# A change to a kernel

A Trainium2 kernel in raw Bass. Each change is traced through the code before it is run; then its result is given, and at the end why.

## The inputs

From the reference program:

~~~python
D_MODEL = 1024
BATCH = 1
SEQ = 256
DEPTH = 2
N_MEM = 256
D_MIX = D_MODEL
NSA_HEADS = 8
NSA_KV_HEADS = 2
NSA_GROUP = NSA_HEADS // NSA_KV_HEADS
HEAD_DIM = 64
D_NSA = NSA_HEADS * HEAD_DIM
D_KV = NSA_KV_HEADS * HEAD_DIM
ROT_DIM = HEAD_DIM // 4
ROPE_THETA = 500000.0
CMP_BLOCK = 32
CMP_STRIDE = 16
CMP_HIDDEN = 256
SEL_BLOCK = 64
SEL_TOPN = 16
WINDOW = 512
Q_BLOCK = 128
D_CONV = D_MIX // 4
CONV_WIDTH = 31
D_POOL = D_MIX // 4
POOL_WINDOWS = (2, 4, 8, 16)
POOL_GROUP = D_POOL // len(POOL_WINDOWS)
IN_SPLITS = (D_NSA,) + (D_KV,) * 6 + (3 * NSA_HEADS, D_CONV, D_CONV, D_POOL)
IN_OFFSETS = tuple(int(v) for v in np.cumsum(IN_SPLITS)[:-1])
D_IN = sum(IN_SPLITS)
XA_HEADS = 4
XA_HEAD_DIM = D_MODEL // XA_HEADS
PEER_HEADS = 8
PEER_KEYS = 128
PEER_EXPERTS = PEER_KEYS ** 2
PEER_QDIM = 256
PEER_HALF = PEER_QDIM // 2
PEER_TOPK = 16
TOKEN_CHUNK = 128
EPS = 1e-6
NEG = -1e30
FORCE = 1e4
kernel_name = 'hymba_style_nsa_conv_pool_peer_block'
~~~

The reference program's inputs, by name, type and shape:

~~~text
x: float32 [1, 256, 1024]
mem: float32 [1, 256, 1024]
positions: int32 [1, 256]
norm_mix_g: float32 [2, 1024]
w_in: float32 [2, 1024, 2072]
cmp_pe: float32 [2, 2, 32, 64]
cmp_w1: float32 [2, 2, 2048, 256]
cmp_w2: float32 [2, 2, 256, 64]
conv_w: float32 [2, 31, 256]
conv_b: float32 [2, 256]
conv_ln_g: float32 [2, 256]
conv_ln_b: float32 [2, 256]
conv_pw_w: float32 [2, 256, 256]
conv_pw_b: float32 [2, 256]
pool_w: float32 [2, 4, 64, 64]
pool_scale: float32 [2, 256]
w_out: float32 [2, 1024, 1024]
norm_xa_g: float32 [2, 1024]
norm_mem_g: float32 [2, 1024]
xa_wq: float32 [2, 1024, 1024]
xa_wkv: float32 [2, 1024, 2048]
xa_wo: float32 [2, 1024, 1024]
norm_ffn_g: float32 [2, 1024]
peer_wq: float32 [2, 1024, 2048]
peer_subkeys: float32 [2, 2, 128, 128]
peer_u: float32 [2, 16384, 1024]
peer_v: float32 [2, 16384, 1024]
final_g: float32 [1024]
~~~

## The kernel

This version passes the check below. Parts that the changes do not touch are left out, as marked.

~~~python
from contextlib import ExitStack
import math
import numpy as np
import concourse.bass as bass
from concourse import mybir
F32 = mybir.dt.float32
I32 = mybir.dt.int32
U32 = mybir.dt.uint32
ALU = mybir.AluOpType
ACT = mybir.ActivationFunctionType
AX = mybir.AxisListType
P = 128
D = 1024
KC = D // P
TILES = 2
S = TILES * P
DEPTH = 2
STAGES = DEPTH * TILES
N_MEM = 256
HEADS, KV_HEADS, HD = 8, 2, 64
CMP_BLOCK, CMP_STRIDE, CMP_HIDDEN = 32, 16, 256
N_CMP = (S - CMP_BLOCK) // CMP_STRIDE + 1
NC = 16
# ... lines 24 to 27 left out
PH, PK, TOPK = 8, 128, 16
EXPERTS = PK * PK
PAIRS = PH * TOPK
EPS = 1e-6
NEG = -1e30
# ... lines 33 to 41 stand in the diff
ZC = {"q": 0, "kc": 512, "vc": 640, "ks": 768, "vs": 896, "kw": 1024, "vw": 1152, "pool": 1280}
ZW = 1536
SMALL = {}
# ... lines 45 to 82 left out
PLAN = ["rank1", "rank_pairs1", "look_up1", "gates1", "rank2", "mix_norm", "zq", "ab", "rank_pairs2", "gates2",
# ... lines 84 to 90 left out
MEM_PLAN = ["rank1", "mix_norm", "ab", "rank_pairs1", "gates1", "look_up1", "rank2", "conv_in", "rank_pairs2",
            "conv0", "conv1", "zq", "look_up2", "gates2", "zk1", "conv2", "zk2", "rope", "rank3", "turn_kv",
# ... lines 93 to 99 stand in the diff
FIRST_PLAN = ["mix_norm", "rope_tables", "ab", "conv_in", "zq", "mem_norm", "conv0", "zk1", "conv1", "mem_gain",
              "zk2", "rope", "turn_kv", "cmp_in", "branch_gates", "cmp_hidden", "cmp_hidden_turn", "cmp_kv",
              "sel_scores", "conv2", "mem_kv0", "sel_turn", "mem_kv1", "conv3", "cmp_scores", "conv_norm",
              "mem_kv2", "cmp_probs", "mem_kv3", "win_scores", "mem_kv4", "cmp_out", "conv_act", "sel_out",
              "win_turn", "mem_kv5", "conv_silu", "win_out", "small_branches", "mix_turn", "wo0", "wo1",
              "keep_warm_xa", "xa_norm", "xq0", "xq1", "xa_scores", "mem_kv6", "xa_turn", "mem_kv7", "xa_out", "xo0",
              "xo1", "keep_warm_ffn", "ffn_norm", "pq0", "sub_scores0", "rank0", "rank_pairs0", "look_up0", "pq1",
# ... lines 107 to 128 stand in the diff
TURN_PARTS.append(2 * math.pi - sum(TURN_PARTS))
ROUNDER = 1.5 * 2 ** 23
SIGNALS = [
# ... lines 132 to 135 left out
    "x_mixed", "x_attended", "norm_var", "norm_rstd", "xs_max", "xs_probs", "experts_ranked", "mem_gained",
    "rope_reduced", "zeroed", "routed",
    "scalar_step", "norm_squares", "norm_std", "x_normed", "z_copied", "gate_exp", "b_exp", "q_turned",
# ... lines 139 to 146 stand in the diff
    with ExitStack() as ctx:
        def sb(name, shape, dt=F32):
# ... lines 149 to 160 stand in the diff
        area2 = sb("area2", [P, 2048])
        area3 = sb("area3", [P, 2048])
# ... lines 163 to 173 left out
        conv = sb("conv", [P, 2, P])
        conv_u = sb("conv_u", [P, 2, P])
# ... lines 176 to 182 stand in the diff
        roots = sb("roots", [P, 3])
        ident_kind = sb("ident_kind", [P, 2, 32])
        fixed = sb("fixed", [P, HEADS + TOPK + HALF + 2 * KC])
        head_mask, iota16, freqs = fixed[:, 0:8], fixed[:, 8:24], fixed[:, 24:32]
        gain_mem = fixed[:, 32:48]
        pos = sb("pos", [P, TILES], I32)
        cos_t = sb("cos_t", [P, TILES * 20 * HALF])
        sin_t = sb("sin_t", [P, TILES * 20 * HALF])
# ... lines 191 to 202 stand in the diff
        top_p = sb("top_p", [P, PH, TOPK], U32)
        h_ps = psum("h_ps", [P, D])
# ... lines 205 to 208 left out
        x_probs = area1[:, 0:XH * N_MEM].rearrange("p (h k) -> p h k", h=XH)
        half_s = area1[:, :].rearrange("p (j n) -> p j n", j=16)
# ... lines 211 to 219 stand in the diff
        o_sum, o_one = area3[:, 1024:1536], area3[:, 1536:2048]
        junk = h_t[:, :, :].rearrange("p c t -> p (c t)")
# ... lines 222 to 229 stand in the diff
        drained = [ctx.enter_context(nc.semaphore(f"bank_drained{j}")) for j in range(BANKS)]
# ... lines 231 to 238 left out
        def stage(dense, experts, mem_layer=None, first=False, last=False):
            plan = LAST_PLAN if last else FIRST_PLAN if first else PLAN if mem_layer is None else MEM_PLAN
            turns = {} if first else LAST_TURNS if last else TURNS if mem_layer is None else MEM_TURNS
# ... lines 242 to 246 left out
            slot = {n: i for i, n in enumerate(blocks)}
# ... lines 248 to 259 stand in the diff
                eng.wait_ge(filled[at[job] % BANKS], at[job] // BANKS + 1)
            def wait_drained(eng, job):
                eng.wait_ge(drained[at[job] % BANKS], at[job] // BANKS + 1)
# ... lines 263 to 266 left out
            class Steps:
                def __init__(self, eng, sem):
                    self.eng, self.sem, self.n = eng, sem, 0
# ... lines 270 to 272 left out
                def settle(self, back=0):
                    if self.n - back > 0:
                        self.eng.wait_ge(self.sem, self.n - back)
# ... lines 276 to 304 stand in the diff
                    def load_tile_consts():
                        sp.dma_start(tcon[:, :], a["tile_consts"][bass.ds(tile, 1), :, :].rearrange(
                            "a p n -> (a p) n")).then_inc(sems["tile_consts_loaded"], 16)
                    if first:
                        sp.dma_start(xs[:, 0:D], a["x"][:, 0, :]).then_inc(sems["x_loaded"], 16)
                        sp.dma_start(ident[:, :], a["ident"]).then_inc(sems["ident_loaded"], 16)
# ... lines 311 to 315 left out
                    def load_gain(source):
                        if experts is not None:
                            sp.wait_ge(sems["h_taken"], 1)
                        sp.dma_start(h_ffn[:, :], source).then_inc(sems["ffn_gain_loaded"], 16)
# ... lines 320 to 325 stand in the diff
                                         "a p n -> (a p) n")).then_inc(w_landed[i % RING], 16)
                        if i == 1:
                            if first:
                                load_tile_consts()
                                sp.dma_start(fixed[:, :], a["fixed"]).then_inc(sems["fixed_loaded"], 16)
                                sp.dma_start(pos[:, :], a["positions"]).then_inc(sems["fixed_loaded"], 16)
                                sp.dma_start(mem_raw, a["mem"]).then_inc(sems["mem_loaded"], 16)
                                sp.dma_start(xs[:, D:2 * D], a["x"][:, 1, :]).then_inc(sems["x_later_loaded"], 16)
                            load_gain(a["ffn_gain"][bass.ds(layer, 1), :, :].rearrange("a p n -> (a p) n"))
                    if last:
                        load_gain(a["final_gain"])
                        for t in range(TILES):
                            sp.wait_ge(sems["out_ready"], t + 1)
                            sp.dma_start(a["out"][t * P:(t + 1) * P, :], xs[:, t * D:(t + 1) * D]).then_inc(
                                sems["out_stored"], 16)
# ... lines 341 to 403 stand in the diff
                                v.tensor_tensor(part, part, acc_pe[c * HT:(c + 1) * HT, r * BLK:(r + 1) * BLK],
                                                ALU.add).then_inc(sems["experts_added"], 1)
                        dve.wait_ge(sems["experts_added"], 4)
                    norms = [0]
                    def norm_tail():
                        norms[0] += 1
                        dve.wait_ge(sems["norm_squares"], norms[0])
                        v.tensor_scalar(st[:, 1:2], st[:, 0:1], 1.0 / D, EPS, ALU.mult, ALU.add).then_inc(
# ... lines 412 to 421 left out
                    def rope_tables():
                        pf = st[:, 64:66]
                        ang, tmp, turns = st[:, 8:24], st[:, 24:40], st[:, 40:56]
# ... lines 425 to 463 left out
                    def mem_norm():
                        norm_tail()
                        norm_tail()
# ... lines 467 to 479 stand in the diff
                            dve.wait_ge(sems["smalls_loaded"], 16)
                        gain_rows(["NT0", "NT1"], "gmix")
                    def conv_in():
# ... lines 483 to 493 left out
                    def conv_taps(lo, hi):
# ... lines 495 to 506 left out
                        if hi == CONV_W:
                            dve.sem_inc(sems["conv_out"], 1)
                    def rope():
# ... lines 510 to 520 left out
                    def branch_gates():
# ... lines 522 to 524 left out
                    def cmp_inputs():
                        dve.wait_ge(sems["k_turned"], 1)
                        at_pe, _ = SMALL["pe"]
# ... lines 528 to 542 left out
                        step.mark(v.tensor_copy(cmp_kt[:, :], bank_of("KC")[:, 0:NC]))
# ... lines 544 to 637 left out
                            sems["conv_silu"], 1)
# ... lines 639 to 694 left out
                    def rank_pairs(q):
                        cand, half_f, _, _, _ = quarter_of(q)
                        pairs = half_v[:, 4 * q:4 * q + 4, :].rearrange("p (h e) k -> p h e k", e=2)
# ... lines 698 to 708 left out
                    def look_up(q):
                        one_hot, half_f, pos_f, e_hi, top_q = quarter_of(q)
                        shape = [P, 2, TOPK, TOPK]
                        for e, (op, by) in enumerate(((ALU.logical_shift_right, 4), (ALU.bitwise_and, 15))):
# ... lines 713 to 716 left out
                            step(v.tensor_tensor(one_hot, one_hot, half_f[:, :, e, :].unsqueeze(2).to_broadcast(shape),
                                                 ALU.mult))
                            step(v.tensor_reduce((e_hi, pos_f)[e], one_hot, AX.X, ALU.add))
# ... lines 720 to 727 stand in the diff
                        dve.wait_ge(sems["gate_exps"], ranked(q))
# ... lines 729 to 735 stand in the diff
                        "mix_norm": mix_norm, "conv_in": conv_in, "conv0": lambda: conv_taps(taps[0], taps[1]),
                        "conv1": lambda: conv_taps(taps[1], taps[2]), "conv2": lambda: conv_taps(taps[2], taps[3]),
# ... lines 738 to 749 left out
                    for i in range(4):
                        steps[f"rank{i}"] = lambda i=i: rank_half(i)
# ... lines 752 to 758 stand in the diff
                        dve.wait_ge(sems["ffn_gain_loaded"], 16)
                        for t in range(TILES):
                            rows = xs[:, t * D:(t + 1) * D]
                            dve.wait_ge(sems["norm_squares"], t + 1)
                            v.tensor_scalar(st[:, 1:2], st[:, 0:1], 1.0 / D, EPS, ALU.mult, ALU.add).then_inc(
# ... lines 764 to 766 left out
                            v.scalar_tensor_tensor(out=rows, in0=rows, scalar=st[:, 3:4], in1=h_ffn[:, :],
                                                   op0=ALU.mult, op1=ALU.mult).then_inc(sems["out_ready"], 1)
                            dve.wait_ge(sems["out_ready"], t + 1)
                @block.scalar
# ... lines 771 to 784 stand in the diff
                        s.activation(squares, src, ACT.Square, accum_out=st[:, 0:1]).then_inc(sems["norm_squares"], 1)
                        act.wait_ge(sems["norm_var"], norms[0])
                        s.activation(st[:, 2:3], st[:, 1:2], ACT.Sqrt).then_inc(sems["norm_std"], 1)
                        act.wait_ge(sems["norm_rstd"], norms[0])
                        s.activation(out, src, ACT.Copy, scale=st[:, 3:4]).then_inc(sems["x_normed"], 1)
# ... lines 790 to 797 left out
                    def copy_bank(out, job, signal=None, func=ACT.Copy, cols=None, view=None, **kw):
# ... lines 799 to 803 left out
                        if signal:
                            wait_drained(act, job)
                            act.sem_inc(sems[signal], 1)
                    def c_t(n):
                        return lambda ap: ap.rearrange("p (c t) -> p c t", c=n)
                    def mem_kv(i):
                        if i < 4:
                            copy_bank(mem_k[:, 2 * i:2 * i + 2, :], f"MK{i}", "mem_k_ready", view=c_t(2))
                        else:
                            half = (i - 4) // 2
# ... lines 814 to 817 left out
                        s.activation(st[:, 8:24], st[:, 8:24], ACT.Sin).then_inc(sems["rope_sin"], 1)
# ... lines 819 to 825 stand in the diff
                    def mix_norm():
# ... lines 827 to 830 left out
                    def conv_in():
                        wait_filled(act, "AB")
                        s.activation(conv_e[:, :, :], bank_of("AB")[:, 256:512].rearrange("p (g t) -> p g t", g=2),
                                     ACT.Exp, scale=-1.0).then_inc(sems["b_exp"], 1)
                    def copy_z(i):
                        if i and experts is not None:
                            act.wait_ge(sems["routed"], i)
                        copy_bank(z[:, i * BLK:(i + 1) * BLK], ("ZQ", "ZK1", "ZK2")[i], "z_copied")
                    def turn_kv():
# ... lines 840 to 842 left out
                        s.activation(kv_n[:, bass.ds(tile * 256, 256)].rearrange("p (k d) -> p k d", k=2),
                                     z[:, ZC["vs"]:ZC["vs"] + 512].rearrange("p (k d) -> p k d", k=2)[:, :, 0:P],
                                     ACT.Copy).then_inc(sems["v_kept"], 1)
                        copy_bank(pool_m[:, :, :], "PM", "pool_mean", cols=256, view=c_t(2))
                        s.activation(pool_prev[:, :], z[:, ZC["pool"]:ZC["pool"] + 256], ACT.Copy).then_inc(
                            sems["pool_kept"], 1)
                    def cmp_hidden():
                        wait_filled(act, "HID")
                        drain(s.activation(hid_parts, bank_of("HID")[:, 0:CMP_HIDDEN], ACT.Copy), "HID")
                    def cmp_hidden_turn():
                        wait_filled(act, "HT")
                        hid = bank_of("HT")
                        s.activation(hid_k[:, :, :], hid[:, 0:64].rearrange("p (c n) -> p c n", c=2),
                                     ACT.Gelu_apprx_tanh).then_inc(sems["cmp_hidden"], 1)
# ... lines 857 to 867 left out
                    def cmp_scores():
# ... lines 869 to 916 left out
                    def xa_out():
                        for i in range(2):
                            copy_bank(xo_t[:, 4 * i:4 * i + 4, :], f"XO{i}", "xo_ready", view=c_t(4))
                    def xa_norm():
# ... lines 921 to 923 left out
                    def ffn_norm():
# ... lines 925 to 931 left out
                    def sub_scores(i):
# ... lines 933 to 937 left out
                    def start():
                        if last:
                            s.activation(junk, xs[:, 0:D], ACT.Square, accum_out=st[:, 0:1]).then_inc(
                                sems["norm_squares"], 1)
                    steps = {
# ... lines 943 to 945 left out
                        "branch_gates": lambda: copy_bank(gates[:, :], "GT", "gate_exp", func=ACT.Exp, cols=24,
                                                          scale=-1.0),
# ... lines 948 to 961 left out
                    for i in range(8):
                        steps[f"mem_kv{i}"] = lambda i=i: mem_kv(i)
                    for i in range(4):
# ... lines 965 to 971 stand in the diff
                                act.wait_ge(sems["experts_added"], 4)
                                act.wait_ge(sems["out_ready"], 1)
                                s.activation(junk, xs[:, D:2 * D], ACT.Square, accum_out=st[:, 0:1]).then_inc(
                                    sems["norm_squares"], 1)
                            act.wait_ge(sems["final_var"], t + 1)
# ... lines 977 to 995 stand in the diff
                        return bank_of(job)
                    def close_job(mm, job):
                        mm.then_inc(filled[at[job] % BANKS], 1)
# ... lines 999 to 1001 left out
                    def turn(job, sources):
                        out = open_job(job)
                        for i, src in enumerate(sources):
                            mm = pe.transpose(out[:, i * P:(i + 1) * P], src, ident[:, :])
                        close_job(mm, job)
                    def product(out, pairs):
                        for i, (lhs, rhs) in enumerate(pairs):
                            mm = pe.matmul(out, lhs, rhs, start=(i == 0), stop=(i == len(pairs) - 1))
# ... lines 1010 to 1018 left out
                    def cols_product(job, w):
                        out = open_job(job)
                        for o in range(4):
                            mm = product(out[:, o * P:(o + 1) * P],
                                         [(w[:, c, o * P:(o + 1) * P], h_t[:, c, :]) for c in range(KC)])
                        close_job(mm, job)
                    def mem_norm():
# ... lines 1026 to 1032 stand in the diff
                            job = f"MK{i}"
                            out = open_job(job)
                            for n in range(2):
                                o = 2 * k + n
                                mm = product(out[:, n * N_MEM:(n + 1) * N_MEM],
                                             [(w[:, c, o * P:(o + 1) * P], mem_g[:, c, :]) for c in range(KC)])
                        else:
                            job = f"MV{i - 4}"
                            mm = product(open_job(job)[:, :],
# ... lines 1042 to 1051 left out
                    def mix_norm():
# ... lines 1053 to 1061 left out
                    def turn_kv():
# ... lines 1063 to 1067 left out
                        for g in range(4):
                            dst = out[(g % 2) * 64:(g % 2) * 64 + 64, (g // 2) * P:(g // 2 + 1) * P]
                            mm = product(dst, [
# ... lines 1071 to 1073 left out
                    def cmp_hidden():
# ... lines 1075 to 1078 left out
                        for i in range(8):
                            for part in range(4):
                                kind, c = part // 2, 2 * i + part % 2
# ... lines 1082 to 1093 left out
                        pe.wait_ge(sems["cmp_hidden"], 1)
# ... lines 1095 to 1155 left out
                    def small_branches():
# ... lines 1157 to 1162 left out
                        pe.wait_ge(sems["conv_silu"], 1)
                        out = open_job("PW")
                        pw = small("pw").rearrange("p (c n) -> p c n", c=2)
                        for o in range(2):
                            mm = product(out[:, o * P:(o + 1) * P],
                                         [(pw[:, c, o * P:(o + 1) * P], conv_u[:, c, :]) for c in range(2)])
                        close_job(mm, "PW")
                    def mix_turn():
                        pe.wait_ge(sems["o_mixed"], 1)
                        turn("OT", [o_sum[:, c * P:(c + 1) * P] for c in range(4)])
                    def wo(i):
                        pe.wait_ge(sems["cat_ready"], 1)
                        rows_product(f"WO{i}", need_weights(f"wo{i}"), cat_t)
                    def xa_scores():
# ... lines 1177 to 1179 left out
                        for i in range(2):
                            out = open_job(f"XS{i}")
                            for k in range(2):
                                h = 2 * i + k
                                mm = product(out[:, k * N_MEM:(k + 1) * N_MEM],
                                             [(xq_t[:, 2 * h + c, :], mem_k[:, 2 * h + c, :]) for c in range(2)])
                            close_job(mm, f"XS{i}")
                    def xa_turn():
# ... lines 1188 to 1191 left out
                    def xa_out():
# ... lines 1193 to 1195 left out
                        for i in range(2):
                            out = open_job(f"XO{i}")
                            for k in range(4):
                                o = 4 * i + k
                                mm = product(out[:, k * P:(k + 1) * P],
# ... lines 1201 to 1203 left out
                    def xo(i):
                        pe.wait_ge(sems["xo_ready"], 2)
                        rows_product(f"XW{i}", need_weights(f"xo{i}"), xo_t)
                    def sub_scores(i):
# ... lines 1208 to 1210 left out
                        for k in range(4):
                            j = 4 * i + k
                            mm = product(out[:, k * P:(k + 1) * P], [(pq_t[:, j, :], subk[:, j % 2, :])])
# ... lines 1214 to 1221 stand in the diff
                    steps = {
                        "start": start, "mem_norm": mem_norm, "mix_norm": mix_norm,
# ... lines 1224 to 1236 left out
                        "xa_norm": lambda: tile_turned(["NX0", "NX1"]), "xa_scores": xa_scores, "xa_turn": xa_turn,
                        "xa_out": xa_out, "ffn_norm": lambda: tile_turned(["NF0", "NF1"]),
# ... lines 1239 to 1243 left out
                    for i in range(8):
                        steps[f"mem_kv{i}"] = lambda i=i: mem_kv(i)
# ... lines 1246 to 1255 stand in the diff
            stage(s + 1, s)
# ... lines 1257 to 1259 left out
def constants():
# ... lines 1261 to 1265 left out
    for tile in range(TILES):
        tok = tile * P + t
# ... lines 1268 to 1285 left out
def kernel(**inputs):
    import concourse.bacc as _bacc
    from concourse.bass_utils import run_bass_kernel_spmd as _run
    given = {n: np.asarray(v) for n, v in inputs.items()}
# ... lines 1290 to 1325 left out
    fixed = np.concatenate([
        head_mask, np.tile(np.arange(TOPK, dtype=np.float32), (P, 1)), np.tile(freqs, (P, 1)),
        given["norm_mem_g"].reshape(DEPTH, KC, P).transpose(2, 0, 1).reshape(P, DEPTH * KC)], 1)
    arrays = {
        "x": given["x"].reshape(TILES, P, D).transpose(1, 0, 2),
        "mem": given["mem"].reshape(2, P, D).transpose(1, 0, 2),
        "positions": given["positions"].reshape(TILES, P).T,
        "blocks": blocks, "smalls": smalls, "tile_consts": tile_consts,
# ... lines 1334 to 1340 stand in the diff
    for name, value in arrays.items():
        value = np.ascontiguousarray(value)
# ... lines 1343 to 1348 stand in the diff
    return result.results[0]["hidden_out"].reshape(1, S, D)
~~~

## The check

Each version is built for the chip and then run in the instruction-level simulator with its race detector on. The run must end, and the outputs must be finite and agree with the reference within bounds. A version can fail by a data race, a semaphore race, a deadlock, NaN or inf, wrong values, a read of memory that it has not written, or a refusal by the build. The simulator fills memory that was never written with NaN and refuses most reads of bytes that still belong to an earlier tile.

## Change 1, to the kernel above

~~~diff
--- before.py
+++ after.py
@@ -33,9 +33,11 @@
 LOWEST = -3.0e38
 THETA, ROT = 500000.0, HD // 4
 HALF = ROT // 2
-B = 8
+B = 2
 NB = PAIRS // B
 QUARTER = NB // 4
+AHEAD = 5
+ROWS = AHEAD * B
 HT = P // 2
 BLK = 512
 RING = 2
@@ -93,7 +95,7 @@
             "rank_pairs3", "cmp_in", "branch_gates", "gates3", "look_up3", "cmp_hidden", "cmp_hidden_turn",
             "cmp_kv", "conv3", "cmp_scores", "sel_scores", "sel_turn", "cmp_probs", "conv_norm", "conv_act",
             "cmp_out", "conv_silu", "sel_out", "win_scores", "small_branches", "win_turn", "win_out", "mix_turn",
-            "wo0", "wo1", "xa_norm", "xq0", "xq1", "xa_scores", "xa_turn", "xa_out", "mem_gain", "xo0", "mem_kv0",
+            "wo0", "wo1", "xa_norm", "xq0", "xq1", "xa_scores", "xa_turn", "xa_out", "xo0", "mem_kv0",
             "mem_kv1", "mem_kv2", "mem_kv3", "mem_kv4", "mem_kv5", "xo1", "mem_kv6", "mem_kv7", "ffn_norm", "pq0",
             "sub_scores0", "rank0", "pq1", "pq2", "sub_scores1", "sub_scores2", "rank_pairs0", "gates0", "look_up0",
             "pq3", "sub_scores3"]
@@ -107,22 +109,26 @@
               "gates0", "pq2", "sub_scores1", "pq3", "sub_scores2", "sub_scores3"]
 LAST_PLAN = ["rank1", "rank_pairs1", "gates1", "look_up1", "rank2", "rank_pairs2", "gates2", "look_up2", "rank3",
              "rank_pairs3", "gates3", "look_up3"]
-def turns(vector, tensor):
+LENGTH = {"mix_norm": 6, "ab": 8, "zq": 8, "zk1": 8, "zk2": 8, "conv_in": 3, "conv": 4, "rope": 3, "branch_gates": 2,
+          "turn_kv": 5, "rank": 5, "rank_pairs": 8, "look_up": 6, "gates": 2, "cmp_in": 6, "cmp_hidden": 6,
+          "cmp_hidden_turn": 2, "cmp_kv": 2, "cmp_scores": 4, "sel_scores": 7, "cmp_probs": 3, "cmp_out": 3,
+          "sel_turn": 4, "win_scores": 7, "sel_out": 8, "conv_norm": 4, "win_turn": 4, "conv_act": 3, "conv_silu": 2,
+          "win_out": 8, "small_branches": 3, "mix_turn": 2, "wo": 9, "xa_norm": 7, "xq": 8, "xa_scores": 6,
+          "xa_turn": 4, "xa_out": 4, "xo": 9, "ffn_norm": 8, "pq": 8, "sub_scores": 2, "mem_kv": 8}
+LAG = 1
+def spread(plan, within):
+    lengths = [LENGTH[name if name in LENGTH else name.rstrip("0123456789")] for name in plan]
+    vector, tensor, done, passed = {}, {}, 0, 0
+    for name, length in zip(plan, lengths):
+        passed += length
+        due = within * passed // sum(lengths)
+        vector[name] = due - done
+        tensor[name] = max(due - LAG, 0) - max(done - LAG, 0)
+        done = due
     return {"vector": vector, "scalar": vector, "tensor": tensor}
-TURNS = turns({"rank_pairs1": 1, "mix_norm": 1, "conv_in": 1, "cmp_hidden": 1, "conv2": 1, "cmp_scores": 1,
-               "sel_turn": 1, "win_scores": 1, "conv_act": 1, "xq0": 1, "xa_out": 1, "ffn_norm": 1, "pq0": 1,
-               "rank_pairs0": 1, "look_up0": 1},
-              {"start": 1, "ab": 1, "look_up3": 1, "conv2": 1, "sel_scores": 1, "sel_turn": 1, "conv_norm": 1,
-               "win_out": 1, "wo1": 1, "xa_scores": 1, "xo1": 1, "rank0": 1, "sub_scores1": 1, "sub_scores2": 1,
-               "look_up0": 1})
-MEM_TURNS = turns({"start": 1, "rank2": 1, "gates2": 1, "rank3": 1, "look_up3": 1, "cmp_scores": 1, "cmp_probs": 1,
-                   "conv_silu": 1, "win_turn": 1, "xq0": 1, "mem_gain": 1, "mem_kv3": 1, "xo1": 1, "pq2": 2},
-                  {"gates2": 1, "conv2": 1, "cmp_in": 1, "look_up3": 1, "cmp_hidden": 1, "cmp_probs": 1,
-                   "conv_silu": 1, "win_turn": 1, "wo1": 1, "xq1": 1, "mem_kv1": 1, "mem_kv3": 1, "sub_scores0": 1,
-                   "look_up0": 2})
-LAST_TURNS = turns({"start": 1, "rank1": 1, "rank2": 2, "rank3": 2, "rank_pairs3": 2, "gates3": 1, "look_up3": 6},
-                   {"start": 1, "rank1": 1, "look_up1": 1, "rank2": 1, "gates2": 1, "look_up2": 2, "rank_pairs3": 1,
-                    "gates3": 2, "look_up3": 5})
+TURNS = spread(PLAN, NB - 2)
+MEM_TURNS = spread(MEM_PLAN, NB - 2)
+LAST_TURNS = spread(LAST_PLAN, 20)
 TURN_PARTS = [6.25]
 for _bits in (10, 20):
     TURN_PARTS.append(round((2 * math.pi - sum(TURN_PARTS)) * 2 ** _bits) / 2 ** _bits)
@@ -139,8 +145,8 @@
     "k_turned", "v_kept", "pool_kept", "cmp_hidden", "cmp_exp", "cmp_turned", "sel_exp", "sel_turned", "win_exp",
     "win_turned", "pool_mean", "conv_std", "conv_exp", "cat_ready", "xq_ready", "xs_exp", "xs_turned", "xo_ready",
     "pq_ready", "pk_ready", "gate_exps", "mem_turned", "mem_k_ready", "mem_v_ready", "rope_sin",
-    "first_routed", "idx_staged", "gathers_issued", "h_taken", "u_free", "v_free", "sums_begun",
-    "gelu_done", "weights_done", "diag_done", "experts_added", "out_ready",
+    "first_routed", "gates_ready", "gates_spread", "h_taken", "dots_done", "slots_free", "mem_g_kept",
+    "gelu_done", "diag_done", "mem_g_loaded", "experts_added", "out_ready",
     "final_var", "final_std",
 ]
 def build_program(nc, a):
@@ -149,12 +155,10 @@
             return ctx.enter_context(nc.sbuf_tensor(name, shape, dt))
         def psum(name, shape):
             return ctx.enter_context(nc.psum_tensor(name, shape, F32))
-        u_rows = sb("u_rows", [P, B, D])
-        v_rows = sb("v_rows", [P, B, D])
+        uv_rows = sb("uv_rows", [P, ROWS, 2, D])
         w_ring = sb("w_ring", [P, RING, KC * BLK])
         mem_k = sb("mem_k", [P, KC, N_MEM])
         mem_v = sb("mem_v", [P, 2, D])
-        mem_t = sb("mem_t", [P, KC, N_MEM])
         xs = sb("xs", [P, TILES * D])
         h_t = sb("h_t", [P, KC, P])
         area1 = sb("area1", [P, 2048])
@@ -176,7 +180,7 @@
         conv_e = sb("conv_e", [P, 2, P])
         smalls = sb("smalls", [P, N_SMALL])
         tcon = sb("tcon", [P, N_TC])
-        diag = sb("diag", [P, 2 * B, HT])
+        diag = sb("diag", [P, ROWS, HT])
         ident_st = sb("ident_st", [P, HT])
         ident = sb("ident", [P, P])
         zero = sb("zero", [P, P])
@@ -191,12 +195,10 @@
         gates = sb("gates", [P, 24])
         st = sb("st", [P, 96])
         idx = sb("idx", [P, PAIRS], I32)
-        idx_batch = sb("idx_batch", [P, 2 * B], I32)
         expert_base = sb("expert_base", [P, 1])
         gate = sb("gate", [P, PAIRS])
-        act_b = sb("act_b", [P, B])
-        gelu_b = sb("gelu_b", [P, B])
-        wgt_b = sb("wgt_b", [P, B])
+        act_b = sb("act_b", [P, AHEAD, B])
+        gelu_b = sb("gelu_b", [P, AHEAD, B])
         half_i = sb("half_i", [P, 16, TOPK], U32)
         half_v = sb("half_v", [P, 16, TOPK])
         top_v = sb("top_v", [P, PH, TOPK])
@@ -211,9 +213,9 @@
         cmp_in = area2[:, 0:1024].rearrange("p (k c n) -> p k c n", k=2, c=16)
         probs_t = area2[:, :].rearrange("p (h c t) -> p h c t", h=HEADS, c=2)
         xprobs_t = area2[:, 0:1024].rearrange("p (h c t) -> p h c t", h=XH, c=2)
-        mem_g_area = area2[:, :].rearrange("p (c m) -> p c m", c=KC)
         pq_t = area2[:, :].rearrange("p (j t) -> p j t", j=16)
         z = area3[:, 0:ZW]
+        pool_m = area3[:, 0:256].rearrange("p (g t) -> p g t", g=2)
         xq_t = area3[:, 0:D].rearrange("p (c t) -> p c t", c=KC)
         hid_parts = area2[:, 1536:1792]
         hid_v = area2[:, 1024:1536].rearrange("p (c h n) -> p c h n", c=4, h=HEADS)
@@ -222,8 +224,7 @@
         cat_t = h_t
         rope_tmp = [area2[:, 1024 + 160 * i:1184 + 160 * i].rearrange("p (h d) -> p h d", h=20) for i in range(4)]
         xo_t = cat_t
-        u_landed = [ctx.enter_context(nc.semaphore(f"u_landed{j}")) for j in range(B)]
-        v_landed = [ctx.enter_context(nc.semaphore(f"v_landed{j}")) for j in range(B)]
+        landed = [ctx.enter_context(nc.semaphore(f"rows_landed{j}")) for j in range(ROWS)]
         sems = {n: ctx.enter_context(nc.semaphore(n)) for n in SIGNALS}
         w_landed = [ctx.enter_context(nc.semaphore(f"w_landed{j}")) for j in range(RING)]
         filled = [ctx.enter_context(nc.semaphore(f"bank_filled{j}")) for j in range(BANKS)]
@@ -248,12 +249,18 @@
             last_use = {b: LAST_USE[b] for b in blocks}
             loads_smalls = dense is not None and (first or mem_layer is None)
             etile = experts % TILES if experts is not None else None
-            mem_g = v_rows[:, 0:2, :].rearrange("p a (c m) -> p (a c) m", m=N_MEM) if first else mem_g_area
-            mem_raw = u_rows[:, 0:2, :]
+            mem_raw, mem_t, mem_g, mem_g_later = (
+                uv_rows[:, i, :, :] if i == 0 else uv_rows[:, i, :, :].rearrange("p a (c m) -> p (a c) m", m=N_MEM)
+                for i in range(4))
+            if not first:
+                mem_g = area2[:, :].rearrange("p (c m) -> p c m", c=KC)
             def ranked(q):
                 return q if q else 1 if first else 4
-            def landed(b):
-                return (experts * NB + b) * 16 + 16
+            def slot_of(k):
+                return k % ROWS
+            def landed_by(k):
+                uses = len(range(k % ROWS, PAIRS, ROWS))
+                return (experts * uses + k // ROWS) * 16 + 16
             def bank_of(job):
                 return bank[at[job] % BANKS]
             def wait_filled(eng, job):
@@ -276,29 +283,17 @@
                 def __call__(self, ins):
                     self.mark(ins)
                     self.settle()
-            def batches(eng, batch, b0, b1):
-                b = b0
-                while b < b1:
-                    pairs = (b1 - b) // 2
-                    if b > 0 and b % 2 == 0 and pairs > 1:
-                        with eng.Fori(b // 2, b // 2 + pairs) as b2:
-                            for k in range(2):
-                                batch(b2 * 2 + k, k)
-                        b += 2 * pairs
-                    else:
-                        batch(b, b % 2)
-                        b += 1
-            def run(eng, name, steps, batch):
+            def run(eng, name, steps, batch_run):
                 b = 0
                 for step_name in ["start"] + plan:
                     if step_name in steps:
                         steps[step_name]()
                     n = turns.get(name, {}).get(step_name, 0)
                     if n:
-                        batches(eng, batch, b, b + n)
+                        batch_run(b, b + n)
                         b += n
                 if experts is not None:
-                    batches(eng, batch, b, NB)
+                    batch_run(b, NB)
             with nc.Block(no_gpsimd_drain=not last) as block:
                 @block.sync
                 def _(sp):
@@ -320,6 +315,13 @@
                     for i, name in enumerate(blocks):
                         if i >= RING:
                             wait_filled(sp, last_use[blocks[i - RING]])
+                        if first and name == "wo0":
+                            sp.wait_ge(sems["mem_gained"], 2)
+                            sp.dma_start(a["mem_gained"], mem_g_later.rearrange("p c m -> p (c m)")).then_inc(
+                                sems["mem_g_kept"], 16)
+                        if mem_layer == 1 and name == "mk1":
+                            wait_filled(sp, "XO1")
+                            sp.dma_start(area2[:, :], a["mem_gained"]).then_inc(sems["mem_g_loaded"], 16)
                         src_layer = mem_layer if name in MEM_BLOCKS else layer
                         sp.dma_start(w_ring[:, i % RING, :],
                                      a["blocks"][bass.ds(src_layer * len(WHERE) + WHERE[name], 1), :, :].rearrange(
@@ -341,63 +343,44 @@
                         sp.wait_ge(sems["out_stored"], 16 * TILES)
                 @block.gpsimd
                 def _(pool):
-                    def stage_idx(source, half):
-                        nc.gpsimd.tensor_copy(idx_batch[:, half * B:(half + 1) * B], source).then_inc(
-                            sems["idx_staged"], 1)
-                    def gather(b, half, staged):
-                        pool.wait_ge(sems["idx_staged"], staged)
-                        pool.sem_inc(sems["gathers_issued"], 1)
-                        for j in range(B):
-                            if b is not None:
-                                pool.wait_ge(sems["u_free"], b * B - B + j + 1)
-                                pool.sem_inc(sems["gathers_issued"], 1)
-                            row = idx_batch[:, half * B + j:half * B + j + 1].bitcast(U32)
-                            nc.gpsimd.indirect_dma_start(
-                                u_rows[:, j, :], None, a["u"],
-                                bass.IndirectOffsetOnAxis(ap=row, axis=0)).then_inc(u_landed[j], 16)
-                        for j in range(B):
-                            if b is not None:
-                                pool.wait_ge(sems["v_free"], (b + 1) * B + j + 1)
-                                pool.sem_inc(sems["gathers_issued"], 1)
-                            row = idx_batch[:, half * B + j:half * B + j + 1].bitcast(U32)
-                            nc.gpsimd.indirect_dma_start(
-                                v_rows[:, j, :], None, a["v"],
-                                bass.IndirectOffsetOnAxis(ap=row, axis=0)).then_inc(v_landed[j], 16)
-                    def next_batch(b, k):
-                        stage_idx(idx[:, bass.ds(b * B, B)], k % 2)
-                        gather(b, k % 2, b)
+                    def gather(k):
+                        nc.gpsimd.tensor_tensor(diag[:, slot_of(k), :], ident_st[:, :],
+                                                gate[:, k:k + 1].to_broadcast([P, HT]), ALU.mult).then_inc(
+                                                    sems["gates_spread"], 1)
+                        nc.gpsimd.indirect_dma_start(
+                            uv_rows[:, slot_of(k), :, :].rearrange("p a n -> p (a n)"), None, a["uv"],
+                            bass.IndirectOffsetOnAxis(ap=idx[:, k:k + 1].bitcast(U32), axis=0)).then_inc(
+                                landed[slot_of(k)], 16)
                     if experts is not None:
-                        for b in range(1, QUARTER):
-                            next_batch(b, b)
-                        with pool.Fori(1, 4) as q:
-                            pool.wait_ge(sems["routed"], q)
-                            for k in range(QUARTER):
-                                next_batch(q * QUARTER + k, k)
+                        for k in range(ROWS, PAIRS):
+                            if k % (PAIRS // 4) == 0:
+                                pool.wait_ge(sems["gates_ready"], k // (PAIRS // 4))
+                            pool.wait_ge(sems["slots_free"], k - ROWS + 1)
+                            gather(k)
                     if not last:
-                        pool.wait_ge(sems["first_routed"], 1)
-                        stage_idx(idx[:, 0:B], 0)
-                        if experts is not None:
-                            gather(NB, 0, NB)
-                        else:
-                            gather(None, 0, 1)
+                        pool.wait_ge(sems["gates_ready"], 1 if first else 4)
+                        if first:
+                            pool.wait_ge(sems["mem_g_kept"], 16)
+                        for k in range(ROWS):
+                            if experts is not None:
+                                pool.wait_ge(sems["slots_free"], max(range(k, PAIRS, ROWS)) + 1)
+                            gather(k)
                 @block.vector
                 def _(dve):
                     v = nc.vector
                     step = Steps(dve, sems["vector_step"])
-                    def expert_batch(b, half):
-                        for j in range(B):
-                            dve.wait_ge(u_landed[j], landed(b))
-                            v.tensor_tensor_reduce(u_rows[:, j, :], u_rows[:, j, :], h_ps[:, :], 1.0, 0.0,
-                                                   ALU.mult, ALU.add, act_b[:, j:j + 1]).then_inc(sems["u_free"], 1)
-                        dve.wait_ge(sems["gelu_done"], b + 1)
-                        v.tensor_tensor(wgt_b[:, :], gelu_b[:, :], gate[:, bass.ds(b * B, B)],
-                                        ALU.mult).then_inc(sems["weights_done"], 1)
-                        dve.wait_ge(sems["weights_done"], b + 1)
+                    def batch_run(b0, b1):
+                        for k in range(b0 * B, b1 * B):
+                            dve.wait_ge(landed[slot_of(k)], landed_by(k))
+                            u_row = uv_rows[:, slot_of(k), 0, :]
+                            v.tensor_tensor_reduce(u_row, u_row, h_ps[:, :], 1.0, 0.0, ALU.mult, ALU.add,
+                                                   act_b[:, k // B % AHEAD, k % B:k % B + 1]).then_inc(
+                                                       sems["dots_done"], 1)
                     def experts_start():
                         v.tensor_copy(h_ps[:, :], h_ffn[:, :]).then_inc(sems["h_taken"], 1)
                         dve.wait_ge(sems["h_taken"], 1)
                     def experts_end():
-                        dve.wait_ge(sems["v_free"], B * (NB + 2))
+                        dve.wait_ge(sems["slots_free"], PAIRS)
                         for r in range(2):
                             for c in range(2):
                                 part = xs[r * HT:(r + 1) * HT, bass.ds(etile * D + c * BLK, BLK)]
@@ -467,13 +450,10 @@
                         dve.wait_ge(sems["fixed_loaded"], 32)
                         dve.wait_ge(sems["x_later_loaded"], 16)
                     def mem_gain():
-                        if first:
-                            dve.wait_ge(sems["mem_turned"], 4)
-                        else:
-                            wait_filled(dve, "XO1")
-                        v.tensor_tensor(mem_g, mem_t[:, :, :],
-                                        gain_mem[:, mem_layer * KC:(mem_layer + 1) * KC].unsqueeze(2).to_broadcast(
-                                            [P, KC, N_MEM]), ALU.mult).then_inc(sems["mem_gained"], 1)
+                        dve.wait_ge(sems["mem_turned"], 4)
+                        for gained, of in ((mem_g, 0), (mem_g_later, 1)):
+                            v.tensor_tensor(gained, mem_t, gain_mem[:, of * KC:(of + 1) * KC].unsqueeze(2).to_broadcast(
+                                [P, KC, N_MEM]), ALU.mult).then_inc(sems["mem_gained"], 1)
                     def mix_norm():
                         norm_tail()
                         if loads_smalls:
@@ -720,8 +700,6 @@
                         if q == 0:
                             step(v.tensor_copy(expert_base[:, :], small("first")))
                         step(v.tensor_scalar(e_hi, e_hi, float(PK), expert_base[:, :], ALU.mult, ALU.add))
-                        if experts is not None and q == 0:
-                            dve.wait_ge(sems["idx_staged"], QUARTER - 1)
                         v.tensor_tensor(idx[:, 32 * q:32 * q + 32].rearrange("p (h k) -> p h k", h=2), e_hi,
                                         pos_f, ALU.add).then_inc(sems["routed" if q else "first_routed"], 1)
                     def expert_gates(q):
@@ -729,7 +707,8 @@
                         g3 = gate[:, 32 * q:32 * q + 32].rearrange("p (h k) -> p h k", h=2)
                         step(v.tensor_reduce(st[:, 76:78], g3, AX.X, ALU.add))
                         step(v.reciprocal(st[:, 78:80], st[:, 76:78]))
-                        step(v.tensor_tensor(g3, g3, st[:, 78:80].unsqueeze(2).to_broadcast([P, 2, TOPK]), ALU.mult))
+                        v.tensor_tensor(g3, g3, st[:, 78:80].unsqueeze(2).to_broadcast([P, 2, TOPK]),
+                                        ALU.mult).then_inc(sems["gates_ready"], 1)
                     taps = [CONV_W * i // 4 for i in range(5)]
                     steps = {
                         "start": start, "rope_tables": rope_tables, "mem_norm": mem_norm, "mem_gain": mem_gain,
@@ -752,7 +731,7 @@
                         steps[f"rank_pairs{i}"] = lambda i=i: rank_pairs(i)
                         steps[f"look_up{i}"] = lambda i=i: look_up(i)
                         steps[f"gates{i}"] = lambda i=i: expert_gates(i)
-                    run(dve, "vector", steps, expert_batch)
+                    run(dve, "vector", steps, batch_run)
                     if experts is not None:
                         experts_end()
                     if last:
@@ -771,14 +750,18 @@
                 def _(act):
                     s = nc.scalar
                     step = Steps(act, sems["scalar_step"])
-                    def expert_batch(b, half):
-                        act.wait_ge(sems["u_free"], b * B + B)
-                        s.activation(gelu_b[:, :], act_b[:, :], ACT.Gelu_apprx_tanh).then_inc(sems["gelu_done"], 1)
-                        act.wait_ge(sems["weights_done"], b + 1)
-                        for j in range(B):
-                            act.wait_ge(sems["v_free"], b * B + j + 1)
-                            s.activation(diag[:, half * B + j, :], ident_st[:, :], ACT.Copy,
-                                         scale=wgt_b[:, j:j + 1]).then_inc(sems["diag_done"], 1)
+                    def batch_run(b0, b1):
+                        for b in range(b0, b1):
+                            act.wait_ge(sems["dots_done"], b * B + B)
+                            s.activation(gelu_b[:, b % AHEAD, :], act_b[:, b % AHEAD, :],
+                                         ACT.Gelu_apprx_tanh).then_inc(sems["gelu_done"], 1)
+                            act.wait_ge(sems["gelu_done"], b + 1)
+                            for k in range(b * B, b * B + B):
+                                if k >= ROWS:
+                                    act.wait_ge(sems["gates_spread"], k - ROWS + 1)
+                                s.activation(diag[:, slot_of(k), :], diag[:, slot_of(k), :], ACT.Copy,
+                                             scale=gelu_b[:, b % AHEAD, k % B:k % B + 1]).then_inc(
+                                                 sems["diag_done"], 1)
                     norms = [0]
                     def norm(src, out, squares):
                         norms[0] += 1
@@ -819,7 +802,7 @@
                     def mem_norm():
                         act.wait_ge(sems["mem_loaded"], 16)
                         for m in range(2):
-                            norm(mem_raw[:, m, :], mem_raw[:, m, :], v_rows[:, 2, :])
+                            norm(mem_raw[:, m, :], mem_raw[:, m, :], uv_rows[:, 4, 0, :])
                         for i in range(4):
                             copy_bank(mem_t[:, (i % 2) * 4:(i % 2) * 4 + 4, (i // 2) * P:(i // 2 + 1) * P],
                                       f"MT{i}", "mem_turned", view=c_t(4))
@@ -965,7 +948,7 @@
                         steps[f"pq{i}"] = lambda i=i: queries(i)
                         steps[f"gates{i}"] = lambda i=i: gate_exps(i)
                         steps[f"sub_scores{i}"] = lambda i=i: sub_scores(i)
-                    run(act, "scalar", steps, expert_batch)
+                    run(act, "scalar", steps, batch_run)
                     if last:
                         for t in range(TILES):
                             if t == 1:
@@ -977,19 +960,17 @@
                             s.activation(st[:, 2:3], st[:, 1:2], ACT.Sqrt).then_inc(sems["final_std"], 1)
                 @block.tensor
                 def _(pe):
-                    def expert_batch(b, half):
-                        for j in range(B):
-                            pe.wait_ge(v_landed[j], landed(b))
-                            pe.wait_ge(sems["diag_done"], b * B + j + 1)
-                            pe.sem_inc(sems["sums_begun"], 1)
+                    def batch_run(b0, b1):
+                        for k in range(b0 * B, b1 * B):
+                            pe.wait_ge(sems["diag_done"], k + 1)
                             for c in range(2):
                                 for r in range(2):
                                     tok = slice(r * HT, (r + 1) * HT)
                                     mm = pe.matmul(acc_pe[c * HT:(c + 1) * HT, r * BLK:(r + 1) * BLK],
-                                                   diag[tok, half * B + j, :],
-                                                   v_rows[tok, j, c * BLK:(c + 1) * BLK], start=False, stop=False,
-                                                   skip_group_check=True)
-                            mm.then_inc(sems["v_free"], 1)
+                                                   diag[tok, slot_of(k), :],
+                                                   uv_rows[tok, slot_of(k), 1, c * BLK:(c + 1) * BLK], start=False,
+                                                   stop=False, skip_group_check=True)
+                            mm.then_inc(sems["slots_free"], 1)
                     def open_job(job):
                         if at[job] >= BANKS:
                             pe.wait_ge(drained[at[job] % BANKS], at[job] // BANKS)
@@ -1026,7 +1007,10 @@
                         for m in range(2):
                             turn_normed([f"MT{2 * m}", f"MT{2 * m + 1}"], mem_raw[:, m, :])
                     def mem_kv(i):
-                        pe.wait_ge(sems["mem_gained"], 1)
+                        if first:
+                            pe.wait_ge(sems["mem_gained"], 1)
+                        else:
+                            pe.wait_ge(sems["mem_g_loaded"], 16)
                         w = need_weights(MEM_BLOCKS[i // 2])
                         k = i % 2
                         if i < 4:
@@ -1214,8 +1198,6 @@
                         close_job(mm, f"PK{i}")
                     def start():
                         if experts is not None:
-                            for _ in range(2 * B):
-                                pe.sem_inc(sems["v_free"], 1)
                             for c in range(2):
                                 pe.matmul(acc_pe[:, c * 512:(c + 1) * 512], zero[:, :], xs[:, 0:512], start=True,
                                           stop=False, skip_group_check=True)
@@ -1246,10 +1228,9 @@
                     for i in range(4):
                         steps[f"pq{i}"] = lambda i=i: cols_product(f"PQ{i}", need_weights(f"pq{i}"))
                         steps[f"sub_scores{i}"] = lambda i=i: sub_scores(i)
-                    run(pe, "tensor", steps, expert_batch)
+                    run(pe, "tensor", steps, batch_run)
             nc.gpsimd.sem_clear(range(stage_sems[0], stage_sems[-1] + 1))
             nc.all_engine_barrier(sem_only=True)
-        pool_m = sb("pool_m", [P, 2, P])
         stage(0, None, mem_layer=0, first=True)
         stage(1, 0, mem_layer=1)
         with nc.Fori(1, STAGES - 1) as s:
@@ -1334,7 +1315,7 @@
         "ident": np.eye(P, dtype=np.float32), "fixed": fixed,
         "ffn_gain": np.tile(given["norm_ffn_g"][:, None, :], (1, P, 1)),
         "final_gain": np.tile(given["final_g"][None, :], (P, 1)),
-        "u": given["peer_u"].reshape(DEPTH * EXPERTS, D), "v": given["peer_v"].reshape(DEPTH * EXPERTS, D),
+        "uv": np.concatenate([given["peer_u"], given["peer_v"]], 2).reshape(DEPTH * EXPERTS, 2 * D),
     }
     nc = _bacc.Bacc("TRN2", target_bir_lowering=False, num_devices=1)
     args, sent = {}, {}
@@ -1343,6 +1324,7 @@
         sent[f"{name}_in"] = value
         args[name] = nc.dram_tensor(f"{name}_in", value.shape, mybir.dt.from_np(value.dtype),
                                     kind="ExternalInput").ap()
+    args["mem_gained"] = nc.dram_tensor("mem_gained", (P, KC * N_MEM), F32, kind="Internal").ap()
     args["out"] = nc.dram_tensor("hidden_out", (S, D), F32, kind="ExternalOutput").ap()
     build_program(nc, args)
     result = _run(nc, [sent], core_ids=[0])
~~~

### Trace

1. Hunks in order.
- `B` 8→2: `NB` = 64, `AHEAD` = 5, `ROWS` = 10.
- `mem_gain` leaves `MEM_PLAN`.
- Turns come from `spread`: 62 batches within the plan, 20 for the last stage, PE lagging by 1.
- New signals: `gates_ready`, `gates_spread`, `dots_done`, `slots_free`, `mem_g_kept`, `mem_g_loaded`.
- `uv_rows` [P,10,2,1024] replaces `u_rows`, `v_rows`, `mem_t`.
- `diag` has 10 slots; `act_b`, `gelu_b` are [P,5,2].
- `pool_m` aliases `area3[:, 0:256]`.
- `landed[0..9]`, `landed_by`; mem views sit in slots 0–3; `run` is unrolled.
- SP stores and reloads `mem_gained` in DRAM.
- Pool writes `diag` and gathers; DVE takes dots; ACT scales `diag` in place; PE reads slots.
- `mem_gain` writes both layers; the `idx_staged` wait goes; `gates_ready` is raised.
- Host builds `uv`.

2. Build. SBUF: 80 KiB of `uv_rows` against 32+32+8 removed; `diag` falls 1.5 KiB, `pool_m` 1 KiB; net about +5 KiB. The total cannot be formed from printed lines. Pool operands `diag`, `ident_st`, `gate` are SBUF. `spread` names: `conv0`→`conv`, `mem_kv0`→`mem_kv`, `rank_pairs1`→`rank_pairs` resolve; most of `PLAN` is left out.

3. `landed_by`. uses = 13 for slots 0–7, 12 for slots 8–9. Per stage, slot 0 gets k = 10…120 (12) plus the prologue (1) = 13; slot 9 gets 19…119 (11) + 1 = 12. Stage 1, k=0: 16. k=127: slot 7, (0+12)·16+16 = 208, the 13th gather. experts=1, k=0: 224, the 14th. The counts agree, given that `landed` lies outside the cleared range; the definition of `stage_sems` is left out, and the former arrays were declared at the same place before `sems`. One gather per slot is in flight, since reuse waits `slots_free >= k - ROWS + 1`.

4. Slot reuse. Gather k=10 waits `slots_free >= 1`: PE's last matmul of k=0. The Trainium skill, "TensorE: Matmul & The Clock Gate", states that matmuls end in order, so all four are done. PE waited `diag_done >= 1`, after ACT waited `dots_done >= 2`, after DVE waited `landed`. That chain covers both the arrival of the v half and the end of DVE's use of the u half. Prologue: slot 0 waits 121, slot 7 waits 128, slot 9 waits 120, each the last use. `experts_end` waits 128 = the total.

5. `diag`. ACT waits `gates_spread >= k - 9` for k ≥ 10; k=10 is Pool's first increment in the stage, k=127 the 118th. For k < 10 the write came from the previous stage's prologue. Is it complete, with `no_gpsimd_drain` set and `gates_spread` cleared right after ten unwaited increments? Each `tensor_tensor` precedes its gather on Pool, and the clear is issued by GpSimd itself. The removed `stage_idx` was waited on by Pool; these ten are waited on by nobody. What block exit and `all_engine_barrier(sem_only=True)` guarantee is not in the printed lines, and the Trainium skill does not say. This remains a possible fault, not a shown one.

6. `act_b`, `gelu_b`. DVE rewrites `act_b[:, 0]` at k=10, after `landed`, after `slots_free >= 1`, after `diag_done >= 1`, after Gelu of batch 0. Ordered. Gelu of batch 5 overwrites `gelu_b[:, 0]`, read by the copies of k=0,1; `dots_done >= 12` needs gather 11, which needs `slots_free >= 2`, hence `diag_done >= 2`. Closed. The scale read follows `gelu_done >= b + 1`.

7. `idx` against Pool's gathers. The wait on `routed` is gone; Pool now waits only `gates_ready >= q` at k = 32, 64, 96. `look_up(q)` writes `idx[:, 32q:32q+32]`; `expert_gates(q)` raises `gates_ready`. Does the gate step follow the look-up?
- `PLAN` begins `look_up1`, `gates1`: look-up first, with waited steps between.
- `MEM_PLAN`: `"gates1", "look_up1"`; `"gates3", "look_up3"`; `"gates0", "look_up0"`.
- `LAST_PLAN`: `gates1, look_up1`, `gates2, look_up2`, `gates3, look_up3`.
In these, `gates_ready` rises before `idx` is written. An indirect order through `slots_free` must be tested.

8. Stage 1 (`MEM_PLAN`), lengths: first line 5,6,8,8,2,6,5,3,8 = 51; second 4,4,8,6,2,8,4,8,3,5,5 = 57; third 8,6,2,2,6,6,2 = 32; fourth 2,4,4,7,4,3,4,3 = 31; fifth 3,2,8,7,3,4,8,2 = 37; sixth 9,9,7,8,8,6,4,4,9,8 = 72; seventh 40+9+16+8+8 = 81; eighth 2,5,8,8,2,2,8,2,6 = 43; last 10. Total 414.
- q=1: passed 29 at `gates1`, due 62·29//414 = 4. Gather 32 needs `slots_free >= 23`, so batch 11, which DVE runs after `look_up1` and its later waited steps. Ordered.
- q=3: passed 126 at `gates3`, due 18. Gather 96 needs batch 43, long after `look_up3`. Ordered.
- q=0: `gates0` passed 398, due 59; `look_up0` passed 404, due 60; the end gives 62. `gates_ready` = 4 at `gates0`. Prologue k=0 waits `slots_free >= 121`, batch 60, which DVE runs after `look_up0` (batches 0–59 come before it or directly after it: batch 59 runs after `gates0`... see step 9).

9. Exact placement: the batches of a step run after it. After `gates0` batches up to 58 have run; after `look_up0`, batch 59; after `pq3` (412, due 61) batch 60. Slots 0–7 wait 121–128. Slot 8 waits `slots_free >= 119` and slot 9 waits 120, but Pool reaches them after slot 7's wait for 128. So every prologue gather follows DVE dots issued after the `idx` write. That write increments `first_routed`, which nobody now waits for. Between it and the dot of batch 59 DVE has only `landed` waits; `pq3` and `sub_scores3` show no printed DVE step. So no semaphore wait on the `idx[:, 0:32]` write's own increment covers its completion; only later DVE instructions' completions (`dots_done`) stand behind it. The Trainium skill, "PSUM — Partial Sum Buffer", states the VectorE queue is strict FIFO; completion of later dots after the earlier write is plausible but not stated.

10. First stage: `look_up0` precedes `gates0`, whose waited `step` calls follow the write; Pool waits `gates_ready >= 1`. Closed. Last stage: total 63; `gates1` passed 15, due 4; `gates2` 36, due 11; `gates3` 57, due 18. Gather 64 needs batch 27, gather 96 batch 43, both after the look-ups. No deadlock: batch 16 waits for `gates1`, already done.

11. Write-after-read on `idx[:, 0:32]`, `gate[:, 0:32]`: gathers up to 31 landed and were scaled by batch 15, long before `gates0`.

12. `pool_m` = `z[:, 0:256]`, the q columns. ACT writes it in `turn_kv` by `copy_bank(pool_m…, "PM")`. The signal `q_turned` indicates q is transposed from `z`; in `PLAN` orders printed, `rope` precedes `turn_kv`. The bodies of `rope`, PE `turn_kv` and ACT's first lines in `turn_kv` are left out, so whether q is consumed first cannot be shown. `xq_t` overwrites `area3` only after `small_branches`.

13. `mem_gained`. SP stores after `mem_gained >= 2`; Pool waits `mem_g_kept >= 16` before overwriting slot 3. Slot 2 (`mem_g`) is read by PE in `mem_kv7`, before `pq0`, `sub_scores0`, `rank0`, `gates0`. The reload into `area2` waits `XO1` filled, the same guard the DVE write had, after `xprobs_t` reads. The ring does not deadlock: the `mk1` load needs only `xa_out` and `xo0`, earlier in the plan. `mk1` is taken to be in `MEM_BLOCKS`, which is left out. The DRAM store's semaphore was waited in stage 0, before the barrier.

14. Weighing. No fault certain on every schedule was found. The possible ones: the unwaited prologue `diag` writes and `gates_spread` increments at stage 0's end, the `pool_m` alias, and the `idx` write in stage 1. The riskiest is the gather reading `idx` after `gates0`; `pool.wait_ge(sems["slots_free"], max(range(k, PAIRS, ROWS)) + 1)` closes it through later DVE dots. The forecast is a pass, with a data race as the main alternative.

Verdict before the run: it passes the check (chance of passing: 57 in 100).

### Result

The version failed with a semaphore race.

~~~text
SemaphoreRace: Pool (I-1747) clears semaphore 178:gates_spread from 10 to 0 but is not ordered after these increments of it, which may then land after it:
  Pool (I-105) (incremented it to 1)
  Pool (I-109) (incremented it to 2)
  Pool (I-113) (incremented it to 3)
  Pool (I-117) (incremented it to 4)
  Pool (I-121) (incremented it to 5)
  Pool (I-125) (incremented it to 6)
  Pool (I-129) (incremented it to 7)
  Pool (I-133) (incremented it to 8)
~~~

## Trying a fix

Step 5 found this: ten prologue `tensor_tensor` writes of `diag` raise `gates_spread` and nothing in the stage waits for them. The message's clear, Pool I-1747 on semaphore 178 from 10 to 0, is stage 0's; it names eight increments, I-105 to I-133. A repair can supply a Pool wait for 10, or 128 with experts.

~~~diff
--- before.py
+++ after.py
@@ -366,4 +366,5 @@
                                 pool.wait_ge(sems["slots_free"], max(range(k, PAIRS, ROWS)) + 1)
                             gather(k)
+                        pool.wait_ge(sems["gates_spread"], ROWS if experts is None else PAIRS)
                 @block.vector
                 def _(dve):
~~~

The wait counts every increment of its stage: 10 in the first, 118 + 10 = 128 in the others; the last stage has only 118, which the scalar engine's final wait covers. It also completes the `diag` writes before the next stage scales them. No deadlock follows, since Pool itself makes all the increments. The risk lies in stages not yet judged: the scalar waits beside later Pool increments, the `idx` order in `MEM_PLAN`, and the `pool_m` alias. Chance of passing: 77 in 100.

The patched version passed the check.

The pass confirms the missing wait as the fault; the patched version was not run on a chip. The patch cures it: one wait for 10 or 128 puts every `gates_spread` increment and every prologue `diag` write before the clear. It gives up only the overlap of Pool's last writes with the end of the stage, and no part of the change. The last stage needs no such wait, and the check asked for no other change.

## Why change 1 failed

The rule is that a clear has to be ordered after every increment, and Pool's program order does not give that for its compute increments. The simulator's message states it. In the passing kernel Pool's only compute increment, in `stage_idx`, was followed by `pool.wait_ge(sems["idx_staged"], staged)`.

A late increment is possible on a chip too (not run). The Trainium skill, "PSUM — Partial Sum Buffer", states that a sequencer waits only for earlier instructions to be dispatched, not completed, and counts semaphore operations as sequencer work. A late increment would survive into the next stage, so ACT's `k - ROWS + 1` wait would no longer prove that Pool has written that slot.

The trace in hindsight. Step 5 reached the place. It noted "these ten are waited on by nobody" and then closed with "This remains a possible fault, not a shown one". It left open that block exit or the barrier might order the increments. The printed code helps with neither: `no_gpsimd_drain=not last` is true in the first stage, and `sem_clear` stands before `all_engine_barrier`. The step also missed the rule on dispatch against completion cited above, which bears on the clear itself. Step 14 listed this fault first, yet ranked the gather reading `idx` as the riskiest, forecast a pass and named a data race as the alternative.

Step 8 was garbled on batch 59 and step 9 corrected it; the total of 414 recounts correctly. The doubts of steps 9 and 12 were not borne out: the patched version leaves the `idx` write and the `pool_m` alias untouched, and it passes in the simulator.

To carry over. When a change adds a `then_inc` on a semaphore that is cleared at the end of a stage, find what orders its every increment before the clear in every kind of stage, the first included. A wait for its final count that precedes the clear is one way. With the GpSimd drain switched off, Pool's program order does not supply that ordering for its compute increments.
